# A change to a kernel

A Trainium2 kernel in raw Bass. Each change is traced through the code before it is run; then its result is given, and at the end why.

## The inputs

From the reference program:

~~~python
D_MODEL = 1024
BATCH = 1
SEQ = 256
DEPTH = 2
N_HEADS = 16
HEAD_DIM = D_MODEL // N_HEADS
NSA_KV_HEADS = 4
NSA_GROUP = N_HEADS // NSA_KV_HEADS
CMP_BLOCK = 32
CMP_STRIDE = 16
CMP_HIDDEN = 256
SEL_BLOCK = 64
SEL_TOPK = 16
WINDOW = 512
NSA_QBLOCK = 64
FOX_QBLOCK = 128
D_FF = int(round(8 * D_MODEL / 3 / 256)) * 256
N_BUCKETS = 32
MAX_DISTANCE = 128
N_A_LAYERS = DEPTH // 2
N_B_LAYERS = DEPTH - N_A_LAYERS
HD = N_HEADS * HEAD_DIM
KVD = NSA_KV_HEADS * HEAD_DIM
NSA_IN = HD + 6 * KVD + 3 * N_HEADS
EPS = 1e-6
NEG_INF = -1e30
SEL_FORCE = 1e4
kernel_name = 'yoco_nsa_fox_macaron_trunk'
_drawn_inputs = setup_inputs
def setup_inputs(seed: int = 0) -> dict:
    key = jax.random.key(seed)
    ks = jax.random.split(key, 17)
    nrm = jax.random.normal
    f32 = jnp.float32
    x = nrm(ks[0], (BATCH, SEQ, D_MODEL), f32)
    norm_g = 1.0 + 0.05 * nrm(ks[1], (DEPTH, 3, D_MODEL), f32)
    ffn_w_in = nrm(ks[2], (DEPTH, 2, D_MODEL, 2 * D_FF), f32) * D_MODEL ** -0.5
    ffn_w_out = nrm(ks[3], (DEPTH, 2, D_FF, D_MODEL), f32) * D_FF ** -0.5
    nsa_w_in = nrm(ks[4], (N_A_LAYERS, D_MODEL, NSA_IN), f32) * D_MODEL ** -0.5
    nsa_cmp_pos = 0.5 * nrm(ks[5], (N_A_LAYERS, 2, CMP_BLOCK, HEAD_DIM), f32)
    nsa_cmp_w1 = nrm(ks[6], (N_A_LAYERS, 2, CMP_BLOCK * HEAD_DIM, CMP_HIDDEN), f32) * (CMP_BLOCK * HEAD_DIM) ** -0.5
    nsa_cmp_w2 = nrm(ks[7], (N_A_LAYERS, 2, CMP_HIDDEN, HEAD_DIM), f32) * CMP_HIDDEN ** -0.5
    nsa_w_out = nrm(ks[8], (N_A_LAYERS, HD, D_MODEL), f32) * HD ** -0.5
    rel_bias = 0.5 * nrm(ks[9], (N_BUCKETS, N_HEADS), f32)
    kv_norm_g = 1.0 + 0.05 * nrm(ks[10], (D_MODEL,), f32)
    fox_w_kvf = jnp.concatenate([nrm(ks[11], (D_MODEL, 2 * HD), f32) * D_MODEL ** -0.5,
                                 0.1 * nrm(ks[12], (D_MODEL, N_HEADS), f32) * D_MODEL ** -0.5], axis=1)
    fox_b_f = 4.0 + 0.5 * nrm(ks[13], (N_HEADS,), f32)
    fox_w_q = nrm(ks[14], (N_B_LAYERS, D_MODEL, HD), f32) * D_MODEL ** -0.5
    fox_w_out = nrm(ks[15], (N_B_LAYERS, HD, D_MODEL), f32) * HD ** -0.5
    final_g = 1.0 + 0.05 * nrm(ks[16], (D_MODEL,), f32)
    return {'x': x, 'norm_g': norm_g, 'ffn_w_in': ffn_w_in, 'ffn_w_out': ffn_w_out,
            'nsa_w_in': nsa_w_in, 'nsa_cmp_pos': nsa_cmp_pos, 'nsa_cmp_w1': nsa_cmp_w1,
            'nsa_cmp_w2': nsa_cmp_w2, 'nsa_w_out': nsa_w_out, 'rel_bias': rel_bias,
            'kv_norm_g': kv_norm_g, 'fox_w_kvf': fox_w_kvf, 'fox_b_f': fox_b_f,
            'fox_w_q': fox_w_q, 'fox_w_out': fox_w_out, 'final_g': final_g}
def setup_inputs(seed=0):
    import zlib
    import numpy as np
    out = dict(_drawn_inputs(seed))
    spreads = {}
    factors = {'kv_norm_g': 4.158}
    for name, (base, spread) in spreads.items():
        noise = np.random.default_rng([zlib.crc32(name.encode()), seed]).standard_normal(out[name].shape)
        drawn = base * np.exp(spread * noise) if base else spread * noise
        out[name] = __import__('jax').numpy.asarray(drawn.astype(out[name].dtype))
    for name, factor in factors.items():
        out[name] = (out[name] * factor).astype(out[name].dtype)
    return out
~~~

## The kernel

This version passes the check below. Parts that the changes do not touch are left out, as marked.

~~~python
import math
from contextlib import ExitStack
import numpy as np
import concourse.bass as bass
from concourse import mybir
F32 = mybir.dt.float32
F32R = mybir.dt.float32r
ALU = mybir.AluOpType
ACT = mybir.ActivationFunctionType
AX = mybir.AxisListType
P = 128
SEQ, D = 256, 1024
NT = SEQ // P
KT = D // P
H, DH = 16, 64
G = 4
KVD = G * DH
DFF = 2816
FC = 256
NJ = DFF // FC
CMP_BLOCK, CMP_STRIDE, CMP_HIDDEN = 32, 16, 256
NCMP = (SEQ - CMP_BLOCK) // CMP_STRIDE + 1
GN = G * NCMP
HN = 8 * NCMP
NB, MAXD = 32, 128
NG = 3 * H
EPS = 1e-6
NEG = -1e30
SCALE = DH ** -0.5
VP = 2 * DH + 1
OS = DH + 2
# ... lines 32 to 38 stand in the diff
    for kind in KINDS:
        rows = [] if j == 0 else pending[:1] if kind == "n" else pending
        pending = pending[len(rows):] + ([j] if kind == "n" else [j, j + 1])
        found.append((kind, j, rows))
        j += 1 if kind == "n" else 2
    return found, pending
SEGMENTS, LAST_ROWS = segments()
STAGES = {j: i for i, (kind, j, rows) in enumerate(SEGMENTS)}
PAIRS = [j for kind, j, rows in SEGMENTS if kind == "s"]
def ffn_order():
    order = []
    for kind, j, rows in SEGMENTS:
        if kind == "n":
            order += [("a", j), ("b", j)] + [("o", r) for r in rows]
        else:
            order += [("M1", j), ("M5", j), ("o", rows[0]), ("M2", j), ("M6", j)]
            order += [("o", r) for r in rows[1:]] + [("M3", j), ("M7", j), ("M4", j)]
    return order + [("o", r) for r in LAST_ROWS]
ORDER = ffn_order()
UNIT_OF = {name: i for i, name in enumerate(ORDER)}
def hidden_blocks():
    where = {}
    for kind, j, rows in SEGMENTS:
        where[j] = 0 if kind == "s" or not rows else where[rows[0]]
        if kind == "s":
            where[j + 1] = 2
    return where
BLOCK_OF = hidden_blocks()
def turns_before(j):
    return sum(1 if kind == "n" else 2 for kind, i, rows in SEGMENTS if i < j)
NTURNS = turns_before(NJ)
NSEG = len(SEGMENTS)
FFN_UNITS = len(ORDER)
U_FFN0 = 0
U_NSA = U_FFN0 + FFN_UNITS
U_CMP = [U_NSA + 6, U_NSA + 10]
U_NSAQ = [U_NSA + 8, U_NSA + 12]
U_NSA_OUT = U_NSA + 14
U_FFN1 = U_NSA_OUT + 4
U_KV = U_FFN1 + FFN_UNITS
U_FFN2 = U_KV + 8
U_FOXQ = U_FFN2 + FFN_UNITS
U_FOX_OUT = U_FOXQ + 4
U_FFN3 = U_FOX_OUT + 4
U_END = U_FFN3 + FFN_UNITS
U_FFN = [U_FFN0, U_FFN1, U_FFN2, U_FFN3]
def ring_loads():
    count, last, loads = [0] * RING, [None] * RING, {}
    for u in range(U_END):
        if not any(b <= u < b + FFN_UNITS and ORDER[u - b][0] not in "abo" for b in U_FFN):
            slot = len(loads) % RING
            count[slot] += 1
            loads[u] = (slot, count[slot], last[slot])
            last[slot] = u
    return loads
LOADS = ring_loads()
# ... lines 95 to 102 left out
    before = ADD_BEFORE[name]
# ... lines 104 to 113 left out
def yoco_trunk(nc, x, norm_g, ffn_w_in, ffn_w_out, nsa_w_in, nsa_cmp_pos, nsa_cmp_w1, nsa_cmp_w2,
               nsa_w_out, rel_bias, kv_norm_g, fox_w_kvf, fox_b_f, fox_w_q, fox_w_out, final_g, out):
    ctx = ExitStack()
    with ctx:
# ... lines 118 to 221 left out
        def of_ffn(u):
            for f, b in enumerate(U_FFN):
# ... lines 224 to 226 left out
        def unit_source(u):
# ... lines 228 to 231 left out
            return {"M1": b11, "M2": b21, "M3": b22, "M5": x, "M6": b11, "M7": b12, "M4": x}[kind]
# ... lines 233 to 250 left out
        s_lo = sem("unit_lo")
        s_used = sem("unit_used")
# ... lines 253 to 292 left out
        s_glo = sem("hidden_lo")
# ... lines 294 to 360 left out
        def _(sp):
            def load(u, halves):
                slot, count, last = LOADS[u]
                if last is not None:
                    sp.wait_ge(s_lo, last + 1)
# ... lines 366 to 383 left out
            def pair_weights(f, n, i):
                b, j = U_FFN[f], PAIRS[n]
# ... lines 386 to 391 left out
                elif i == 0:
                    u = b + UNIT_OF["M7", PAIRS[n - 1]]
                    sp.wait_ge(s_tw, 4 * (len(PAIRS) * f + n))
                    sp.wait_ge(s_lo, u + 1)
# ... lines 396 to 403 left out
            def ffn(f):
                b, n, i = U_FFN[f], 0, None
                for u, (kind, j) in enumerate(ORDER, b):
# ... lines 407 to 416 left out
                    if n < len(PAIRS) and (kind, j) == (("o", 0) if n == 0 else ("b", PAIRS[n - 1] + 2)):
                        i = 0
                    if i is not None and kind in "abo":
                        for i in range(i, i + LOADS_AT_ONCE):
# ... lines 421 to 455 left out
        def _(pe):
# ... lines 457 to 481 left out
            def unit_in(slot, half, banks, need):
                pe.wait_ge(s_lo, need)
# ... lines 484 to 489 left out
            def first_chunk_of_all(banks):
# ... lines 491 to 495 left out
                pe.wait_ge(s_lo, 1)
# ... lines 497 to 500 left out
                pe.wait_ge(s_lo, 2)
# ... lines 502 to 504 left out
            def first_chunk(b, banks, name, banks_free=None):
                for t in range(NT):
                    for half in range(2):
                        u = b + half
                        pe.wait_ge(s_tlo, 4 * TURNS.index(name) + 2 * t + half + 1)
                        pe.wait_ge(s_lo, u + 1)
# ... lines 511 to 519 left out
            def last_chunk(b, banks, following, banks_free=None):
                for t in range(NT):
                    for half in range(2):
                        u = b + half
                        pe.wait_ge(s_lo, u + 1)
# ... lines 525 to 539 left out
            def out_columns(u, j, t, n, k, first=False, last=False):
# ... lines 541 to 543 left out
                return three(acc[2 * t + n][:, :], hidden_hi[:, kh, tok], hidden_lo[:, kh, tok],
                             whi[u % RING][:, col], wlo[u % RING][:, col], first, last)
            def out_rows(f, j):
                u = U_FFN[f] + UNIT_OF["o", j]
                pe.wait_ge(s_lo, u + 1)
                pe.wait_ge(s_glo, NTURNS * f + turns_before(j + 1))
# ... lines 550 to 554 left out
            def out_last(u, j, t):
                for n in range(2):
                    out_columns(u, j, t, n, 0)
                    mm = out_columns(u, j, t, n, 1, last=True)
                    mm.then_inc(s_used if (t, n) == (1, 1) else s_out_bank, 1)
            def product(f, j, name, a, bank, start, stop):
                u = U_FFN[f] + UNIT_OF[name, j]
                a_hi, a_lo = token_block(a)
                pe.wait_ge(s_lo, u + 1)
# ... lines 564 to 571 left out
            def hidden_turn(f, j):
                pe.wait_ge(s_g, 2 * (NSEG * f + STAGES[j]) + 2)
                pe.wait_ge(s_glo, NTURNS * f + turns_before(j))
                for k in range(2):
                    for t in range(NT):
                        mm = pe.transpose(tb[0][:, k * SEQ + t * P:k * SEQ + (t + 1) * P],
                                          gg[:, t, k * P:(k + 1) * P], ident[:, :])
                mm.then_inc(s_gt, 1)
            def pair_turn(f, j, t):
                pe.wait_ge(s_g, 2 * (NSEG * f + STAGES[j]) + t + 1)
                pe.wait_ge(s_glo, NTURNS * f + turns_before(j) + t)
                for k in range(4):
                    mm = pe.transpose(tb[0][:, k * P:(k + 1) * P], (c22 if t else c12)[:, k * P:(k + 1) * P],
                                      ident[:, :])
                mm.then_inc(s_gt, 1)
            def ffn_chunk(f, j, rows):
                b, i = U_FFN[f], STAGES[j]
                kind, before, _ = SEGMENTS[i - 1]
                pairs = len(PAIRS) * f + sum(p < j for p in PAIRS)
                u = b + UNIT_OF["a", j]
                pe.wait_ge(s_lo, u + 1)
                if kind == "s":
                    pe.wait_ge(s_u3, pairs)
                rows4(u % RING, 0, 0, inb[0][:, :])
                if kind == "s":
                    pe.wait_ge(s_silu, 2 * (NSEG * f + i - 1) + 1)
                rows4(u % RING, 0, 1, inb[1][:, :]).then_inc(s_used, 1)
                if kind == "s":
                    pair_turn(f, before, 1)
                if before == 0:
                    hidden_turn(f, 0)
                    rstd_rows("kv" if f == 2 else f"ffn{f}")
                unit_in((u + 1) % RING, 1, inb, u + 2)
                for r in rows:
                    out_rows(f, r)
                hidden_turn(f, j)
            def ffn_pair(f, j, rows):
                n = len(PAIRS) * f + PAIRS.index(j) + 1
                product(f, j, "M1", "A11", inb[1], True, False)
                if j == PAIRS[0]:
                    pe.wait_ge(s_alo, 4 * f + 1)
                product(f, j, "M5", "S1", tb[1], True, False)
                out_rows(f, rows[0])
                pe.wait_ge(s_m1, n)
                product(f, j, "M2", "A12", inb[1], False, True)
                if j == PAIRS[0]:
                    pe.wait_ge(s_alo, 4 * f + 2)
                product(f, j, "M6", "S2", inb[0], True, False)
                for r in rows[1:]:
                    out_rows(f, r)
                if j == PAIRS[0]:
                    pe.wait_ge(s_alo, 4 * f + 3)
                pe.wait_ge(s_m5, n)
                product(f, j, "M3", "S4", tb[1], False, True)
                if j == PAIRS[0]:
                    pe.wait_ge(s_alo, 4 * f + 4)
                pe.wait_ge(s_u2, n)
                product(f, j, "M7", "S3", inb[0], False, True)
                pe.wait_ge(s_c12, n)
                product(f, j, "M4", "A22", tb[1], True, True)
                pair_turn(f, j, 0)
            def ffn(f, following=None):
                b = U_FFN[f]
                if f == 0:
                    first_chunk_of_all(acc[0:2])
                    pe.wait_ge(s_setup, 2)
                else:
                    first_chunk(b, acc[0:2], f"ffn{f}", [(s_nat_a, 9), (s_nat_d, 9)] if f == 2 else None)
                for kind, j, rows in SEGMENTS[1:]:
                    if kind == "n":
                        ffn_chunk(f, j, rows)
                    else:
                        ffn_pair(f, j, rows)
                j, last = LAST_ROWS
                u = b + FFN_UNITS - 2
                pe.wait_ge(s_lo, u + 1)
                for k in range(2):
                    for n in range(2):
                        out_columns(u, j, 0, n, k)
                pe.wait_ge(s_lo, u + 2)
                pe.wait_ge(s_glo, NTURNS * f + NTURNS)
                out_last(u + 1, last, 0)
                for n in range(2):
                    out_columns(u, j, 1, n, 0)
                if following:
                    turn(following, 0)
                for n in range(2):
                    mm = out_columns(u, j, 1, n, 1)
                mm.then_inc(s_used, 1)
                out_last(u + 1, last, 1)
            def tail(cols):
                for k in range(KT):
                    col = slice(k * cols, (k + 1) * cols)
                    mm = three(acc[2][0:cols, 0:SEQ], gwhi[:, col], gwlo[:, col], thi[:, k, :], tlo[:, k, :],
                               k == 0, k == KT - 1)
                mm.then_inc(s_tail, 1)
            def round_(r, parts):
                if r % 12 >= 2:
                    pe.wait_ge(s_ra, r - 1)
                    pe.wait_ge(s_rd, r - 1)
                for k, src in enumerate(parts):
                    for t in range(NT):
                        mm = pe.transpose(tb[r % 2][:, k * SEQ + t * P:k * SEQ + (t + 1) * P],
                                          src(t), ident[:, :])
                mm.then_inc(s_rt, 1)
            def kv_round(r, kind, g0):
                round_(r, [lambda t, g=g: kd[:, t, kind, g].rearrange("p u d -> p (u d)")
                           for g in (g0, g0 + 1)])
            def pair_round(r, m, i):
                round_(r, [lambda t, p=p: m[:, t, p * P:(p + 1) * P] for p in (2 * i, 2 * i + 1)])
            def scores(n, kidx, p):
                if n % 16 >= 2:
                    pe.wait_ge(s_nmax, n - 1)
                for t in (1, 0):
                    keys = (t + 1) * P
                    c0 = 0 if t else SEQ
                    for h in range(2):
                        rows = slice(h * DH, (h + 1) * DH)
                        mm = pe.matmul(acc[2 * (n % 2) + h][:, c0:c0 + keys], qT[rows, p, t * P:(t + 1) * P],
                                       kT[rows, kidx, 0:keys], start=True, stop=True)
                mm.then_inc(s_qk, 1)
            def turn_probs(n, n_first):
                pe.wait_ge(s_exp, 4 * n + 4)
                if n > n_first:
                    pe.wait_ge(s_pta, 2 * n)
                for h in range(2):
                    parts = [h * P, 2 * P + h * SEQ, 2 * P + h * SEQ + P]
                    for i, c in enumerate(parts):
                        mm = pe.transpose(tb[h][:, i * P:(i + 1) * P], probs[:, n % 2, c:c + P],
                                          ident[:, :])
                    mm.then_inc(s_pt, 1)
            def values(n, n_first, v_of):
                pe.wait_ge(s_pta, 2 * n + 2)
                if n > n_first:
                    pe.wait_ge(s_on, n)
# ... lines 707 to 740 left out
            def project_first(b, first):
                pe.wait_ge(s_lo, b + 1)
                pe.wait_ge(s_olo, first + 2)
                rows4(b % RING, 0, 0, acc[0][:, :])
            def project_out(b, first, following):
                rows4(b % RING, 0, 1, acc[1][:, :]).then_inc(s_used, 1)
                turn_o(3, first)
                pe.wait_ge(s_lo, b + 2)
# ... lines 749 to 787 left out
            def compress(xk, i):
                u = U_CMP[xk] + i
                pe.wait_ge(s_lo, u + 1)
# ... lines 791 to 946 left out
        def _(act):
            def hi(u):
                if u >= U_END:
                    return
                f, b, (kind, j) = of_ffn(u)
                if u in LOADS:
                    act.wait_ge(s_raw[LOADS[u][0]], 32 * LOADS[u][1])
                elif kind in ("M1", "M2", "M3"):
                    arrived = {"M1": s_b11, "M2": s_b21, "M3": s_b22}[kind]
                    act.wait_ge(arrived, 32 * (len(PAIRS) * f + PAIRS.index(j) + 1))
                else:
                    done = ["M5", "M7", "M6", "M4"].index(kind) + 1
                    act.wait_ge(s_tw, 4 * (len(PAIRS) * f + PAIRS.index(j)) + done)
                if u >= RING:
                    act.wait_ge(s_used, u - RING + 1)
                act.copy(whi[u % RING][:, :], unit_source(u)).then_inc(s_hi, 1)
            def hi_quarter(u, i):
                slot, count, last = LOADS[u]
# ... lines 965 to 1008 left out
            def chunk_hidden_hi(f, j):
                act.wait_ge(s_gt, NTURNS * f + turns_before(j) + 1)
                k = BLOCK_OF[j]
                act.copy(hidden_hi[:, k:k + 2, :].rearrange("p k n -> p (k n)"), tb[0][:, :]).then_inc(s_ghi, 1)
            def pair_hidden_hi(f, j, t):
                act.wait_ge(s_gt, NTURNS * f + turns_before(j) + t + 1)
                act.copy(hidden_hi[:, :, t * P:(t + 1) * P], four(tb[0][:, :])).then_inc(s_ghi, 1)
            def tokens_hi(f, name):
                act.wait_ge(s_as, 4 * f + ["S1", "S3", "S2", "S4"].index(name) + 1)
                act.copy(token_block(name)[0], whole_block(f, name)).then_inc(s_ahi, 1)
            def ffn_chunk(f, j, rows):
                b, i = U_FFN[f], STAGES[j]
                kind, before, _ = SEGMENTS[i - 1]
                a = b + UNIT_OF["a", j]
                if kind == "s":
                    pair_hidden_hi(f, before, 1)
                elif before == 0:
                    chunk_hidden_hi(f, 0)
                    act.wait_ge(s_rrow, f + 1)
                    act.copy(rstd_row, tb[1][:, 0:SEQ]).then_inc(s_rc, 1)
                if SEGMENTS[i + 1:i + 2] and SEGMENTS[i + 1][1] == PAIRS[0]:
                    for name in SPLITS:
                        tokens_hi(f, name)
                hi(a + 3)
                act.wait_ge(s_g, 2 * (NSEG * f + i))
                act.wait_ge(s_used, a + 2)
                for t in range(NT):
                    silu_tile(t)
                hi(a + 4)
                for r in rows:
                    u = b + UNIT_OF["o", r]
                    chunk_hidden_hi(f, j)
                    if u + 3 < b + FFN_UNITS:
                        hi(u + 3)
            def ffn_pair(f, j, rows):
                b, i = U_FFN[f], STAGES[j]
                m = {name: b + UNIT_OF[name, j] for name in ("M1", "M5", "M2", "M6", "M3", "M7", "M4")}
                act.wait_ge(s_used, m["M1"] + 1)
                if j == PAIRS[0]:
                    act.wait_ge(s_an, 2 * f + 2)
                act.mul(u3, inb[1][:, :], rstd[:, 0:1]).then_inc(s_m1, 1)
                hi(m["M1"] + 3)
                act.wait_ge(s_used, m["M5"] + 1)
                if j == PAIRS[0]:
                    act.wait_ge(s_as, 4 * f + 3)
                    act.wait_ge(s_alo, 4 * f + 1)
                act.copy(c22, tb[1][:, :]).then_inc(s_m5, 1)
                hi(m["M5"] + 3)
                hi(m["M5"] + 4)
                act.wait_ge(s_used, m["M2"] + 1)
                act.wait_ge(s_g, 2 * (NSEG * f + i))
                act.activation(sa_p, inb[1][:, :], ACT.Silu, scale=rstd[:, 0:1]).then_inc(s_silu, 1)
                hi(m["M2"] + 3)
                hi(m["M6"] + 3)
                for r in rows[1:]:
                    hi(m["M6"] + 4)
                hi(m["M3"] + 3)
                hi(m["M7"] + 3)
                pair_hidden_hi(f, j, 0)
                act.wait_ge(s_c21, len(PAIRS) * f + PAIRS.index(j) + 1)
                act.wait_ge(s_g, 2 * (NSEG * f + i) + 1)
                act.activation(sa_p, u3, ACT.Silu).then_inc(s_silu, 1)
                hi(m["M4"] + 3)
            def ffn(f):
                b = U_FFN[f]
                act.wait_ge(s_in0, f + 1)
                silu_tile(0, acc)
                act.wait_ge(s_used, b + 2)
                silu_tile(1, acc)
                if f:
                    hi(b + 3)
                hi(b + 4)
                for kind, j, rows in SEGMENTS[1:]:
                    if kind == "n":
                        ffn_chunk(f, j, rows)
                    else:
                        ffn_pair(f, j, rows)
                hi(b + FFN_UNITS)
            def chunk_q(bank, c, used):
                act.wait_ge(s_used, used)
                act.mul(xn[:, 0, c * CW:(c + 1) * CW], bank[:, :], rstd_q[:, :]).then_inc(s_nat_a, 1)
            def fox_values(c, bank):
                for u in range(2):
                    c0 = u * (DH + 1)
                    ins = act.mul(vf[:, 0, 4 * c:4 * c + 4, c0:c0 + DH],
                                  bank[:, :].rearrange("p (i u d) -> p i u d", i=4, u=2)[:, :, u, :], rstd[:, 0:1])
                ins.then_inc(s_nat_a, 1)
            def lower(r, dst):
                act.wait_ge(s_rt, r + 1)
                act.copy(dst, tb[r % 2][0:DH, :]).then_inc(s_ra, 1)
            def q_half(r, i):
                act.wait_ge(s_rt, r + 1)
                act.copy(qT[:, 2 * i, :], tb[r % 2][:, 0:SEQ]).then_inc(s_ra, 1)
            def exps(n):
                act.wait_ge(s_nmax, n + 1)
                for i in range(4):
                    t, h = divmod(i, 2)
                    c0, w = (h * P, P) if t == 0 else (2 * P + h * SEQ, SEQ)
                    act.activation(probs[:, n % 2, c0:c0 + w], probs[:, n % 2, c0:c0 + w], ACT.Exp,
                                   bias=nmx[:, n % 4, i:i + 1]).then_inc(s_exp, 1)
            def pt_copy(n):
                for h in range(2):
                    act.wait_ge(s_pt, 2 * n + h + 1)
                    act.copy(pT[:, n % 2, h, :], tb[h][:, 0:3 * P]).then_inc(s_pta, 1)
            def items(n0, count, between):
                for i in range(1, count):
                    pt_copy(n0 + i)
                    if i in between:
                        between[i]()
                    if i + 2 < count:
                        exps(n0 + i + 2)
            for i, (dst, src) in enumerate([
                    (work[0:48, 0:P], norm_g.rearrange("l n (k p) -> (l n k) p", p=P)),
                    (work[48:56, 0:P], kv_norm_g.rearrange("(k p) -> k p", p=P)),
                    (work[0:32, P:2 * P], nsa_cmp_pos.rearrange("l x (t c) d -> (l x t) (c d)", c=2)),
                    (rel_s[:, :], rel_bias)]):
                act.dma_start(dst, src).then_inc(s_small[i], 16)
            act.wait_ge(s_const, 1)
            act.mul(junk[:, 2:3], epst[:, :], 1.0)
            act.wait_ge(s_setup, 1)
            turned_half("ffn0", 0, 0)
            act.wait_ge(s_first, 32)
            for k in range(2):
                act.copy(whi[0][:, k * CW:(k + 1) * CW], raw[0][:, k * CW:(k + 1) * CW]).then_inc(s_half0, 1)
            act.wait_ge(s_raw[0], 32)
            act.copy(whi[0][:, UNIT // 2:UNIT], raw[0][:, UNIT // 2:UNIT]).then_inc(s_hi, 1)
            turned_half("ffn0", 0, 1)
            turned_half("ffn0", 1, 0)
            hi(1)
            turned_half("ffn0", 1, 1)
# ... lines 1139 to 1320 left out
        def _(dve):
# ... lines 1322 to 1326 left out
            def lo(u):
                if u >= U_END:
                    return
                dve.wait_ge(s_hi, u + 1)
                dve.tensor_tensor(wlo[u % RING][:, :], unit_source(u),
                                  whi[u % RING][:, :].bitcast(F32), ALU.subtract).then_inc(s_lo, 1)
            def lo_quarter(u, i, first):
# ... lines 1334 to 1340 left out
                if i == 3:
                    ins.then_inc(s_lo, 1)
# ... lines 1343 to 1376 left out
            def chunk_hidden_lo(f, j):
                dve.wait_ge(s_ghi, NTURNS * f + turns_before(j) + 1)
                k = BLOCK_OF[j]
                dve.tensor_tensor(hidden_lo[:, k:k + 2, :].rearrange("p k n -> p (k n)"), tb[0][:, :],
                                  hidden_hi[:, k:k + 2, :].rearrange("p k n -> p (k n)").bitcast(F32),
                                  ALU.subtract).then_inc(s_glo, 1)
            def pair_hidden_lo(f, j, t):
                dve.wait_ge(s_ghi, NTURNS * f + turns_before(j) + t + 1)
                tok = slice(t * P, (t + 1) * P)
                dve.tensor_tensor(hidden_lo[:, :, tok], four(tb[0][:, :]), hidden_hi[:, :, tok].bitcast(F32),
                                  ALU.subtract).then_inc(s_glo, 1)
# ... lines 1388 to 1409 left out
            def t1_weights(f, j):
                n = len(PAIRS) * f + PAIRS.index(j) + 1
# ... lines 1412 to 1415 left out
            def t3_weights(f, j):
                n = len(PAIRS) * f + PAIRS.index(j) + 1
# ... lines 1418 to 1420 left out
            def t2_weights(f, j):
                n = len(PAIRS) * f + PAIRS.index(j) + 1
                dve.wait_ge(s_tw, 4 * n - 2)
                dve.tensor_tensor(b11, b12, b11, ALU.add).then_inc(s_tw, 1)
            def t4_weights(f, j):
                n = len(PAIRS) * f + PAIRS.index(j) + 1
                dve.wait_ge(s_b21, 32 * n)
                dve.wait_ge(s_tw, 4 * n - 1)
                dve.tensor_tensor(combined(f), b21, b11, ALU.subtract).then_inc(s_tw, 1)
            def ffn_chunk(f, j, rows):
                b, i = U_FFN[f], STAGES[j]
                kind, before, _ = SEGMENTS[i - 1]
                a = b + UNIT_OF["a", j]
                pair = SEGMENTS[i + 1][1] if SEGMENTS[i + 1:i + 2] and SEGMENTS[i + 1][0] == "s" else None
                if kind == "s":
                    pair_hidden_lo(f, before, 1)
                elif before == 0:
                    chunk_hidden_lo(f, 0)
                    token_sums(f)
                if pair == PAIRS[0]:
                    for name in SPLITS:
                        tokens_lo(f, name)
                if pair:
                    t1_weights(f, pair)
                lo(a + 3)
                dve.wait_ge(s_gt, NTURNS * f + turns_before(j))
                for t in range(NT):
                    hidden_tile(2 * (NSEG * f + i) + t, t)
                if pair:
                    t3_weights(f, pair)
                lo(a + 4)
                for r in rows:
                    u = b + UNIT_OF["o", r]
                    chunk_hidden_lo(f, j)
                    if u + 3 < b + FFN_UNITS:
                        lo(u + 3)
                if pair:
                    t2_weights(f, pair)
            def ffn_pair(f, j, rows):
                b, i = U_FFN[f], STAGES[j]
                n = len(PAIRS) * f + PAIRS.index(j) + 1
                m = {name: b + UNIT_OF[name, j] for name in ("M1", "M5", "M2", "M6", "M3", "M7", "M4")}
                lo(m["M1"] + 3)
                t4_weights(f, j)
                lo(m["M5"] + 3)
                lo(m["M5"] + 4)
                lo(m["M2"] + 3)
                dve.wait_ge(s_used, m["M6"] + 1)
                dve.wait_ge(s_m1, n)
                dve.wait_ge(s_gt, NTURNS * f + turns_before(j))
                dve.tensor_tensor(c12, inb[0][:, :], u3, ALU.add).then_inc(s_u2, 1)
                lo(m["M6"] + 3)
                for r in rows[1:]:
                    lo(m["M6"] + 4)
                dve.wait_ge(s_used, m["M3"] + 1)
                dve.wait_ge(s_u2, n)
                dve.tensor_tensor(c12, tb[1][:, :], c12, ALU.add).then_inc(s_c12, 1)
                dve.wait_ge(s_c12, n)
                dve.wait_ge(s_silu, 2 * (NSEG * f + i) + 1)
                dve.tensor_tensor(c12, c12, sa_p, ALU.mult).then_inc(s_g, 1)
                lo(m["M3"] + 3)
                dve.wait_ge(s_used, m["M7"] + 1)
                dve.tensor_tensor(u3, inb[0][:, :], u3, ALU.add).then_inc(s_u3, 1)
                dve.wait_ge(s_u3, n)
                dve.wait_ge(s_m5, n)
                dve.tensor_tensor(c22, c22, u3, ALU.add).then_inc(s_c22, 1)
                lo(m["M7"] + 3)
                pair_hidden_lo(f, j, 0)
                dve.wait_ge(s_used, m["M4"] + 1)
                dve.scalar_tensor_tensor(out=u3, in0=tb[1][:, :], scalar=rstd[:, 1:2], in1=u3, op0=ALU.mult,
                                         op1=ALU.add).then_inc(s_c21, 1)
                dve.wait_ge(s_c22, n)
                dve.wait_ge(s_silu, 2 * (NSEG * f + i) + 2)
                dve.tensor_tensor(c22, c22, sa_p, ALU.mult).then_inc(s_g, 1)
                lo(m["M4"] + 3)
            def ffn(f):
                b = U_FFN[f]
                for t in range(NT):
                    hidden_tile(2 * NSEG * f + t, t, acc)
                if f:
                    lo(b + 3)
                lo(b + 4)
                for kind, j, rows in SEGMENTS[1:]:
                    if kind == "n":
                        ffn_chunk(f, j, rows)
                    else:
                        ffn_pair(f, j, rows)
                lo(b + FFN_UNITS)
                ffn_add(f, 0)
            def ffn_add(f, t):
                for n in range(2):
                    if (t, n) == (1, 1):
                        dve.wait_ge(s_used, U_FFN[f] + FFN_UNITS)
                    else:
                        dve.wait_ge(s_out_bank, 3 * f + 2 * t + n + 1)
                    xc = xs[:, t, n * CW:(n + 1) * CW]
                    dve.scalar_tensor_tensor(out=xc, in0=acc[2 * t + n][:, :], scalar=0.5, in1=xc,
                                             op0=ALU.mult, op1=ALU.add).then_inc(s_xadd, 1)
            def mixer_add(name, b, c, t):
                if c == 1 and t == 0:
                    dve.wait_ge(s_tile0, TILE0.index(name) + 1)
                else:
                    dve.wait_ge(s_used, b + 2 * c + 2)
                xc = xs[:, t, c * CW:(c + 1) * CW]
                dve.tensor_tensor(xc, acc[2 * c + t][:, :], xc, ALU.add).then_inc(s_xadd, 1)
            def chunk_q(bank, c, used):
                dve.wait_ge(s_used, used)
                dve.tensor_scalar(xn[:, 1, c * CW:(c + 1) * CW], bank[:, :], rstd[:, 1:2], SCALE,
                                  ALU.mult, ALU.mult).then_inc(s_nat_d, 1)
            def upper(r, dst):
                dve.wait_ge(s_rt, r + 1)
                dve.tensor_copy(dst, tb[r % 2][DH:P, :]).then_inc(s_rd, 1)
            def q_half(r, i):
                dve.wait_ge(s_rt, r + 1)
                dve.wait_ge(s_ra, r + 1)
                dve.tensor_copy(qT[:, 2 * i + 1, :], tb[r % 2][:, SEQ:2 * SEQ]).then_inc(s_rd, 1)
            def add_max(n, p, table0):
                if n >= 2:
                    dve.wait_ge(s_pt, 2 * (n - 1))
                dve.wait_ge(s_qk, n + 1)
                for i in (2, 3, 0, 1):
                    t, h = divmod(i, 2)
                    bank = acc[2 * (n % 2) + h]
                    if t:
                        dst = probs[:, n % 2, 2 * P + h * SEQ:2 * P + (h + 1) * SEQ]
                        src = bank[:, 0:SEQ]
                        tab = bias[:, 2 * p + h, :]
                    else:
                        dst = probs[:, n % 2, h * P:(h + 1) * P]
                        src = bank[:, SEQ:SEQ + P]
                        tab = table0(2 * p + h)
                    dve.tensor_tensor_reduce(dst, src, tab, 1.0, -3e38, ALU.add, ALU.max,
                                             mx[:, n % 4, i:i + 1]).then_inc(s_max, 1)
                dve.wait_ge(s_max, 4 * n + 4)
                dve.tensor_scalar(nmx[:, n % 4, :], mx[:, n % 4, :], -1.0, None, ALU.mult).then_inc(s_nmax, 1)
            def output(n, p, branch, direct):
                if n:
                    dve.wait_ge(s_on, n)
                dve.wait_ge(s_pv, n + 1)
                if branch is None:
                    sums = inb[0][:, DH + 1:DH + 1 + 4 * OS].rearrange("p (t n) -> p t n", t=2)[:, :, 0:2]
                else:
# ... lines 1563 to 1594 left out
            dve.tensor_tensor(wlo[0][:, UNIT // 2:UNIT], raw[0][:, UNIT // 2:UNIT],
                              whi[0][:, UNIT // 2:UNIT].bitcast(F32), ALU.subtract).then_inc(s_lo, 1)
# ... lines 1597 to 1607 left out
            boundary("nsa", U_NSA + 1, lambda t: ffn_add(0, t))
# ... lines 1609 to 1747 left out
            boundary("kv", U_KV + 1, lambda t: ffn_add(1, t))
# ... lines 1749 to 1795 left out
            boundary("fox", U_FOXQ + 1, lambda t: ffn_add(2, t))
# ... lines 1797 to 1823 left out
            for t in range(NT):
                if t:
                    ffn_add(3, t)
# ... lines 1827 to 1834 left out
        def _(pool):
# ... lines 1836 to 1859 left out
            def join_tokens(f):
                m = whole_tokens(f)
                turned = 4 * TURNS.index(f"ffn{f}")
                pool.wait_ge(s_lo, U_FFN[f] + 2)
# ... lines 1864 to 1871 left out
                     (w2k[:, :, 0, :], nsa_cmp_w2[0, 0].rearrange("(c p) d -> p c d", p=P)),
                     (w2k[:, :, 1, :], nsa_cmp_w2[0, 0].rearrange("(c p) d -> p c d", p=P)),
                     (w2v[:, :, :], nsa_cmp_w2[0, 1].rearrange("(c p) d -> p c d", p=P)),
                     (bf[:, :], fox_b_f.rearrange("(h a) -> h a", a=1))]
            pool.wait_ge(s_used, 8)
            for dst, src in small:
                pool.dma_start(dst, src).then_inc(s_small2, 16)
            after = UNIT_OF["a", PAIRS[0] + 2]
            pool.wait_ge(s_setup, 2)
            pool.wait_ge(s_used, after + 1)
            starts = bucket_starts()
            for b in range(NB):
                near, far = starts[b], starts[b + 1] - 1
                pool.tensor_copy(rows[:, SEQ - 1 - far:SEQ - near],
                                 tbT[:, b:b + 1].broadcast_to([H, far - near + 1]))
            pool.memset(rows[:, SEQ:2 * SEQ], NEG).then_inc(s_rows, 1)
            pool.wait_ge(s_rows, 1)
            pool.dma_start(scratch_b.rearrange("c h m -> h c m"),
                           rows.unsqueeze(1).broadcast_to([H, 16, 512])).then_inc(s_rows_out, 16)
            pool.wait_ge(s_rows_out, 16)
            for h in range(H):
                pool.wait_ge(s_used, after + 4 + h)
                pool.dma_start(bias[:, h, :], bass.AP(tensor=scratch_b.tensor, offset=h * 512 + P - 1,
                                                      ap=[[H * 512 - 8, 16], [-1, 8], [1, SEQ]])
                               ).then_inc(s_bias, 16)
            pool.wait_ge(s_bias, 16 * H)
            step(pool.memset(biasc, NEG))
            end = CMP_BLOCK - 1
            pool.tensor_copy(biasc[:, 1], bias[:, :, end:end + (NCMP - 1) * CMP_STRIDE + 1:CMP_STRIDE])
            pool.tensor_copy(biasc[:, 0, :, 0:7],
                             bias[:, :, P + end:P + end + 6 * CMP_STRIDE + 1:CMP_STRIDE]).then_inc(s_biasc, 1)
            for c, (t, e) in enumerate(CMP_PIECES):
                pool.wait_ge(s_on, 4 * e + 4)
                pool.wait_ge(s_cog, c + 1)
                o = onat[:, t, 8 * e:8 * e + 8, :]
                pool.tensor_tensor(o, o, ctmp, ALU.add).then_inc(s_cadd, 1)
            pool.wait_ge(s_cadd, len(CMP_PIECES))
            for n in range(8, 16):
                pool.wait_ge(s_on, n + 1)
                o = onat[:, :, 2 * (n % 8):2 * (n % 8) + 2, :]
                pool.tensor_tensor(o, o, otmp[:, n % 2], ALU.add).then_inc(s_oadd, 1)
            pool.wait_ge(s_pv, 16)
            pool.memset(vx[:, :].rearrange("p (i n) -> p i n", n=VP)[:, :, DH], 1.0).then_inc(s_ones, 1)
            join_tokens(1)
            pool.wait_ge(s_neg, 1)
            pool.dma_start(scratch_c, raux).then_inc(s_cst, 16)
            pool.wait_ge(s_cst, 16)
            pool.dma_start(bias[:, :, :].rearrange("p h n -> p (h n)"),
                           bass.AP(tensor=scratch_c.tensor, offset=0, ap=[[0, P], [1, H * SEQ]])
                           ).then_inc(s_cb, 16)
            pool.wait_ge(s_cb, 16)
            pool.wait_ge(s_cq, 1)
            join_tokens(2)
            pool.wait_ge(s_used, U_FFN[2] + UNIT_OF["b", PAIRS[-1] + 2] + 1)
            cmask_h = cmask[:, :].unsqueeze(1).broadcast_to([P, 4, P])
            for h in range(0, H, 4):
                d0, d1 = decay0[:, h:h + 4, :], bias[:, h:h + 4, :]
                step(pool.tensor_tensor(d0, d1[:, :, 0:P], cmask_h, ALU.add))
                pool.tensor_tensor(d0, d0, cq[:, 0, h:h + 4].unsqueeze(2).broadcast_to([P, 4, P]), ALU.add)
                step(pool.tensor_tensor(d1, d1, cq[:, 1, h:h + 4].unsqueeze(2).broadcast_to([P, 4, SEQ]),
                                        ALU.add))
                pool.tensor_tensor(d1[:, :, P:SEQ], d1[:, :, P:SEQ], cmask_h, ALU.add).then_inc(s_decay, 1)
            pool.wait_ge(s_on, 24)
            pool.dma_start(finalb, final_g.partition_broadcast(P)).then_inc(s_fg, 16)
            join_tokens(3)
_INS = ["x", "norm_g", "ffn_w_in", "ffn_w_out", "nsa_w_in", "nsa_cmp_pos", "nsa_cmp_w1", "nsa_cmp_w2",
        "nsa_w_out", "rel_bias", "kv_norm_g", "fox_w_kvf", "fox_b_f", "fox_w_q", "fox_w_out", "final_g"]
def kernel(**inputs):
    import concourse.bacc as bacc
    from concourse.bass_utils import run_bass_kernel_spmd
    nc = bacc.Bacc("TRN2", target_bir_lowering=False, num_devices=1)
    arrays, args = {}, []
    for name in _INS:
        a = np.ascontiguousarray(inputs[name])
        arrays[f"in_{name}"] = a
        args.append(nc.dram_tensor(f"in_{name}", a.shape, mybir.dt.from_np(a.dtype), kind="ExternalInput").ap())
    out = nc.dram_tensor("out", (1, SEQ, D), F32, kind="ExternalOutput").ap()
    yoco_trunk(nc, *args, out)
    r = run_bass_kernel_spmd(nc, [arrays], core_ids=[0])
    return r.results[0]["out"]
~~~

## The check

Each version is built for the chip and then run in the instruction-level simulator with its race detector on. The run must end, and the outputs must be finite and agree with the reference within bounds. A version can fail by a data race, a semaphore race, a deadlock, NaN or inf, wrong values, a read of memory that it has not written, or a refusal by the build. The simulator fills memory that was never written with NaN and refuses most reads of bytes that still belong to an earlier tile.

## Change 1, to the kernel above

~~~diff
--- before.py
+++ after.py
@@ -32,7 +32,7 @@
 CW = 512
 UNIT = 4 * CW
 RING = 3
-KINDS = "nnnsnnsnn"
+KINDS = "nnsnnsnnn"
 LOADS_AT_ONCE = 1
 def segments():
     pending, j, found = [], 0, []
~~~

### Trace

1. The diff has one hunk. `KINDS` goes from "nnnsnnsnn" to "nnsnnsnnn". It regenerates `SEGMENTS`, `PAIRS`, `ORDER`, `UNIT_OF`, `BLOCK_OF`, `LOADS`, the Pool threshold `after`, and every wait computed from them. No buffer, bank or semaphore is added.

2. Segments by hand. Old: n0, n1, n2, s3(4), n5, n6, s7(8), n9, n10, with `PAIRS` [3, 7]. New: n0 rows [], n1 [0], s2 [1], n4 [2], n5 [3], s6 [4, 5], n8 [6], n9 [7], n10 [8], with `LAST_ROWS` [9, 10] and `PAIRS` [2, 6]. Both cover 11 chunks with seven n and two s. `NTURNS` stays 7 + 4 = 11 and `NSEG` stays 9. Each ORDER has 7·2 + 2·7 + 11 = 39 units, so the bases do not move.

3. Do the hidden blocks still avoid overwriting unread rows? `BLOCK_OF` becomes 0:0, 1:0, 2:0, 3:2, 4:0, 5:2, 6:0, 7:2, 8:0, 9:2, 10:0. Each n chunk takes the block of `rows[0]`, and `out_rows(f, r)` stands before `hidden_turn(f, j)` on PE, so the old contents are consumed before `s_gt` rises. Chunks 4 and 5 hold blocks 0 and 2 and are both output before `pair_turn(f, 6, 0)`. The last two rows sit in 2 and 0, which are distinct. Closed.

4. New ORDER: a0=0, b0=1, a1=2, b1=3, o0=4, M1=5, M5=6, o1=7, M2=8, M6=9, M3=10, M7=11, M4=12, a4=13, b4=14, o2=15, a5=16, b5=17, o3=18, then M1 of pair 6 = 19. Chunk 1 now has both `before == 0` and the pair's preparation. On DVE `token_sums(f)` precedes `tokens_lo`; on ACT the `rstd_row` copy from `tb[1]` precedes `tokens_hi`; M5 rewrites `tb[1]` only after `s_alo` reaches 4f + 1. That order holds in the printed lines.

5. Can the first pair's weights arrive in time? The SP loop starts them at `("o", 0)` with `i = 0` and then performs `LOADS_AT_ONCE` = 1 step at each unit whose `kind in "abo"`. Four matrices are needed: `b11`, `b12`, `b21`, `b22`; each has its own arrival semaphore at 32 per pair, and `b12` is read by `t2_weights`. One matrix per step gives four steps. Old steps: o0, a2, b2, o1, all ahead of M1.

6. New steps: M units are passed over, so i=0 at o0, i=1 at o1, i=2 at a4, i=3 at b4. Could SP block before reaching b4? Load o1 has slot 2, last a1, wait `s_lo` 3; a4 has slot 0, last b1, wait 4; b4 has slot 1, last o0, wait 5. DVE issues `lo(b + 4)` before the segments, so `s_lo` reaches 5 without any pair weight. DVE can then wait in chunk 1 until these matrices land. The first pair closes on the printed waits.

7. What starts the second pair? The condition is `(kind, j) == (("o", 0) if n == 0 else ("b", PAIRS[n - 1] + 2))`, checked ahead of the step. With n = 1 it needs ("b", 4), unit 14. At that unit's check the fourth step of the first pair is still pending, so n is 0 and the comparison is against ("o", 0): false. Then the i=3 step runs and the first pair is finished. No later unit of this FFN is ("b", 4), so the second pair is never started.

8. Is the old version different here? Its first pair ended at o1, before M1 of pair 3. At ("b", 5) n was already 1, and the trigger fired. The steps b5, o3, a6, b6 fed pair 7. The one fewer n chunk ahead of the first pair is what pushes the fourth step onto the trigger unit.

9. Consequence in FFN 0: chunk 5 is followed by s6, so DVE runs `t1_weights(f, 6)`, and ACT runs `hi(a + 3)` with a = 16, unit 19 = M1, waiting `act.wait_ge(arrived, 32 * (0 + 1 + 1))` = 64 on `s_b11`. That semaphore stops at 32. ACT stays there, `s_hi` cannot reach 20, and PE never gets unit 19. SP's later ring loads then wait on `s_lo` values that cannot come.

10. The bookkeeping lines that advance n and the bodies of `pair_weights` are partly left out. The four-step count rests on the four matrices and on the old schedule having exactly four slots before M1. Pool's `after` = 13 asks `s_used` up to 13 + 4 + 15 = 32; it also stalls once PE stops, as a consequence.

11. Weighing: the block reuse and token order close, and the missed trigger occurs on every schedule, as it is fixed program order in SP's queue. The forecast is that the run will hang in the first FFN at the second pair, with waits on weights that no DMA brings.

Verdict before the run: it deadlocks (chance of passing: 10 in 100).

### Result

The version deadlocked.

~~~text
DeadlockException: Deadlock detected!
simulate(): machine quiescent with 5 timeline(s) still parked — deadlock:
  Core 0: DVE waits for SP, SP waits for DVE.
  Core 0: DVE is stuck at I-7594 (EventSemaphore, just before kernel.py:1415): b11_loaded (Sem130) is 32 and must be >= 64. SP I-209 (DMACopy, kernel.py:383) would add 16, but comes 67 instructions after I-109, where SP is stuck; 5 more instructions would add to it.
  Core 0: SP is stuck at I-109 (DMACopy, kernel.py:367): unit_lo (Sem106) is 19 and must be >= 22. DVE I-7597 (TensorTensor, kernel.py:1331) would add 1, but comes 2 instructions after I-7594, where DVE is stuck; 170 more instructions would add to it.
  Core 0: PL is stuck at I-9239 (DMACopy, kernel.py:1894): unit_used (Sem107) is 19 and must be >= 20. PE I-1024 (Matmult, kernel.py:470) would add 1, but comes 16 instructions after I-1007, where PE is stuck; 170 more instructions would add to it.
  Core 0: ACT is stuck at I-6124 (EventSemaphore, just before kernel.py:962): b11_loaded (Sem130) is 32 and must be >= 64. SP I-209 (DMACopy, kernel.py:383) would add 16, but comes 67 instructions after I-109, where SP is stuck; 5 more instructions would add to it.
  Core 0: PE is stuck at I-1007 (EventSemaphore, just before kernel.py:577): hidden_ready (Sem149) is 8 and must be >= 10. DVE I-7600 (TensorScalarPtr, kernel.py:1375) would add 1, but comes 4 instructions after I-7594, where DVE is stuck; 63 more instructions would add to it.
~~~

## Trying a fix

Step 7 found this fault. DVE and ACT stand on `b11_loaded`, 32 against 64, for the pair at chunk 6 that SP never started; SP's 19 against 22 and the PE and Pool waits follow. The repair tried here starts that pair after the `("b", 4)` unit.

~~~diff
--- before.py
+++ after.py
@@ -415,5 +415,5 @@
                     elif kind == "o":
                         load(u, ffn_out(f, j, u))
-                    if n < len(PAIRS) and (kind, j) == (("o", 0) if n == 0 else ("b", PAIRS[n - 1] + 2)):
+                    if n < len(PAIRS) and (kind, j) == ("o", 0 if n == 0 else PAIRS[n - 1]):
                         i = 0
                     if i is not None and kind in "abo":
~~~

The second trigger becomes unit o2, just after the first pair's likely last step at b4. Steps o2, a5, b5 and o3 then fit before M1. Load o3 waits for `s_lo` 16, while DVE reaches 19 without those matrices, so no cycle forms. The `s_tw` and M7 waits at `i == 0` still guard reuse. The left-out step count and a fault hidden in the shorter lead before the first pair remain the risks; a pass is likelier. Chance of passing: 77 in 100.

The patched version passed the check.

The run confirms that the second pair's loads now start, finish in time and pass the race detector; the patched version was not run on a chip. It cures the fault, giving up no part of the change and adding no wait. That the first pair ends at b4, and that the `s_tw` and M7 waits cover every buffer, rests partly on left-out lines. The trigger is still an equality with one unit, so another schedule string could miss it again.

## Why change 1 failed

The rule is in the code: SP starts a later pair's loads only at the one unit that the trigger names, so n must have advanced before that unit is tested. With "nnnsnnsnn" the extra n chunk ahead of the first pair ended its four steps at o1, before ("b", 5).

A chip would hang too: the Trainium skill's page on debugging hangs lists unsatisfiable semaphore waits.

The trace in hindsight. The trace's forecast was right. Step 7 decided it: the trigger unit b4 is tested before the fourth load step completes. Recounting gives unit 19 for M1 of pair 6, 13 for a4, and ring waits of 3, 4 and 5, as written. Steps 5 to 8 rested on the four-step count that step 10 left open; the failing run bears out its consequence, since only four pairs' worth of increments exist in the program, and the patched version passes with the trigger one unit later. Step 10's Pool stall is confirmed as a consequence: the wait is for 13 + 4 + 3. PE stops earlier than the missing unit of step 9, in `hidden_turn` of chunk 5 at 2 · 4 + 2, because DVE halts before its hidden tiles.

To carry over. When a schedule string moves segments, replay any generator that starts work on an equality with one unit, and check that the previous job's counter has advanced before that unit is tested. Then compare the total increments issued with the total waited for.
